# A change to a kernel

A Trainium2 kernel in Tile for eight cores. Each change is traced through the code before it is run; then its result is given, and at the end why.

## The inputs

From the reference program:

~~~python
D_MODEL = 1024
BATCH = 1
SEQ = 512
DEPTH = 2
CTX_LEN = 256
GRID_W = 64
Q_BLOCK = 128
ROPE_THETA = 10000.0
EPS = 1e-6
F_GROUPS = 4
F_GROUP_DIM = 128
F_WIDTH = F_GROUPS * F_GROUP_DIM
MLA_HEADS = 8
MLA_Q_RANK = 256
MLA_KV_RANK = 256
MLA_NOPE_DIM = 64
MLA_ROPE_DIM = 32
MLA_QK_DIM = MLA_NOPE_DIM + MLA_ROPE_DIM
MLA_V_DIM = 64
MLA_WIDTH = MLA_HEADS * MLA_V_DIM
GQA_HEADS = 8
GQA_KV_HEADS = 2
GQA_GROUP = GQA_HEADS // GQA_KV_HEADS
GQA_HEAD_DIM = 64
GQA_WIDTH = GQA_HEADS * GQA_HEAD_DIM
GQA_KV_WIDTH = GQA_KV_HEADS * GQA_HEAD_DIM
N_BRANCHES = 3
D_FF = 4 * D_MODEL
N_MOD = 6
KV_COLS = MLA_KV_RANK + MLA_ROPE_DIM + 2 * GQA_KV_WIDTH
KV_SPLITS = (MLA_KV_RANK, MLA_KV_RANK + MLA_ROPE_DIM, MLA_KV_RANK + MLA_ROPE_DIM + GQA_KV_WIDTH)
REST_SPLITS = (F_WIDTH, F_WIDTH + MLA_Q_RANK, F_WIDTH + MLA_Q_RANK + GQA_WIDTH)
IN_COLS = KV_COLS + F_WIDTH + MLA_Q_RANK + GQA_WIDTH + N_BRANCHES * D_MODEL
kernel_name = "hybrid_fourier_mla_gqa_dit_prefix"
def setup_float32(seed: int = 0) -> dict:
    key = jax.random.key(0)
    ks = iter(jax.random.split(key, 32))
    def nrm(shape, scale):
        return jax.random.normal(next(ks), shape, jnp.float32) * scale
    def gain(shape):
        return 1.0 + nrm(shape, 0.02)
    L, D = DEPTH, D_MODEL
    beta = (8.0 * DEPTH) ** -0.25
    return {
        "x": nrm((BATCH, SEQ, D), 1.0),
        "c": nrm((BATCH, D), 1.0),
        "ctx": nrm((BATCH, CTX_LEN, D), 1.0),
        "c_ctx": nrm((D,), 1.0),
        "w_ada": nrm((L, D, N_MOD * D), 0.5 * D ** -0.5),
        "b_ada": nrm((L, N_MOD * D), 0.01),
        "w_in": nrm((L, D, IN_COLS), D ** -0.5),
        "b_gate": nrm((L, N_BRANCHES * D), 0.01),
        "mla_q_g": gain((L, MLA_Q_RANK)),
        "mla_kv_g": gain((L, MLA_KV_RANK)),
        "w_uq": nrm((L, MLA_Q_RANK, MLA_HEADS * MLA_QK_DIM), MLA_Q_RANK ** -0.5),
        "w_uk": nrm((L, MLA_KV_RANK, MLA_HEADS * MLA_NOPE_DIM), MLA_KV_RANK ** -0.5),
        "w_uv": nrm((L, MLA_KV_RANK, MLA_HEADS * MLA_V_DIM), MLA_KV_RANK ** -0.5),
        "gqa_q_g": gain((L, GQA_HEAD_DIM)),
        "gqa_k_g": gain((L, GQA_HEAD_DIM)),
        "w_fo": nrm((L, F_WIDTH, D), F_WIDTH ** -0.5),
        "w_mo": nrm((L, MLA_WIDTH, D), MLA_WIDTH ** -0.5),
        "w_go": nrm((L, GQA_WIDTH, D), GQA_WIDTH ** -0.5),
        "w_o": nrm((L, D, D), beta * D ** -0.5),
        "ln1_g": gain((L, D)),
        "ln1_b": nrm((L, D), 0.02),
        "w1": nrm((L, D, D_FF), D ** -0.5),
        "w2": nrm((L, D_FF, D), beta * D_FF ** -0.5),
        "ln2_g": gain((L, D)),
        "ln2_b": nrm((L, D), 0.02),
    }
def setup_float32(seed=0):
    import zlib
    import numpy as np
    out = dict(_drawn_inputs(seed))
    spreads = {}
    factors = {'ctx': 8.0,
     'c_ctx': 5.103,
     'b_ada': 6.855,
     'b_gate': 8.0,
     'mla_q_g': 8.0,
     'mla_kv_g': 8.0,
     'w_uq': 8.0,
     'w_uk': 8.0,
     'w_uv': 2.696,
     'gqa_q_g': 8.0,
     'gqa_k_g': 8.0,
     'w_go': 2.734}
    for name, (base, spread) in spreads.items():
        noise = np.random.default_rng([zlib.crc32(name.encode()), seed]).standard_normal(out[name].shape)
        drawn = base * np.exp(spread * noise) if base else spread * noise
        out[name] = __import__('jax').numpy.asarray(drawn.astype(out[name].dtype))
    for name, factor in factors.items():
        out[name] = (out[name] * factor).astype(out[name].dtype)
    return out
def setup_inputs():
    return {k: jnp.asarray(v).astype(jnp.bfloat16) for k, v in setup_float32(0).items()}
~~~

## The kernel

This version passes the check below. Parts that the changes do not touch are left out, as marked.

~~~python
import numpy as np
import concourse.bass as bass
import concourse.tile as tile
from concourse import mybir
F32 = mybir.dt.float32
F16 = mybir.dt.float16
BF = mybir.dt.bfloat16
AF = mybir.ActivationFunctionType
OP = mybir.AluOpType
AX = mybir.AxisListType
CORE = ("core_a", "core_b", "hbm")
GROUPS = [list(range(8))]
NT = 96
EPS = 1e-6
ALPHA = 4.0 ** 0.25
def input_shard_spec():
    return {
        "x": (None, CORE, None),
        "ctx": (None, CORE, None),
        "w1": (None, None, CORE),
        "w2": (None, CORE, None),
        "w_ada": (None, None, CORE),
        "b_ada": (None, CORE),
    }
def _rope_tables():
    rows = np.repeat(np.arange(8), 64).astype(np.float64)
    cols = np.tile(np.arange(64), 8).astype(np.float64)
    def ang(d):
        n = d // 4
        fr = 10000.0 ** (-np.arange(n) / n)
        return np.concatenate([rows[:, None] * fr, cols[:, None] * fr], axis=-1)
# ... lines 32 to 41 left out
def _dft():
    def cs(n):
        i = np.arange(n)
        a = 2 * np.pi * ((i[:, None] * i[None, :]) % n) / n
        return np.cos(a) / np.sqrt(n), -np.sin(a) / np.sqrt(n)
    cd, sd = cs(128)
    dfeat = np.concatenate([cd, -sd], axis=1)
    c5, s5 = cs(512)
    c2, s2 = cs(256)
    fx = np.stack([c5, s5]).reshape(2, 8, 4, 16, 512).transpose(1, 3, 2, 0, 4).reshape(128, 4, 2, 512)
    fc = np.stack([c2, s2]).reshape(2, 8, 2, 16, 256).transpose(1, 3, 2, 0, 4).reshape(128, 2, 2, 256)
    return dfeat.astype(np.float16), fx.astype(np.float16), fc.astype(np.float16)
def kernel(tc, ins, outs):
    nc = tc.nc
    V, S, G, T, Y = nc.vector, nc.scalar, nc.gpsimd, nc.tensor, nc.sync
# ... lines 57 to 64 left out
    pid = Y.partition_id()
    def a2a_many(pairs, pattern="R P S F -> S P R F", kind="rearrange", sizes=None):
        dsts = [p[0] for p in pairs]
        with tc.collective(replica_groups=GROUPS, shared_outs=dsts, sems=1) as cc:
            (recv,) = cc.sems
            inc = 0
            for dst, src, *own in pairs:
                inc += cc.remote_dma_broadcast_einops(dst, src, remote_sem=recv,
                                                      **(own[0] if own else {kind: pattern, "sizes": sizes}))
            cc.wait_inc(recv, inc, acquire=dsts)
    def a2a(dst, src, *a, **k):
        a2a_many([(dst, src)], *a, **k)
    dep = mybir.DependencyInfo(mybir.DependencyClass.Sync, mybir.DependencyReason.DATA)
# ... lines 78 to 80 left out
    def hold(m):
        gate[:] = [m] * window[0]
    def wload(o, i):
        d = Y.dma_start(out=o, in_=i)
        if gate:
            tc.add_manual_dep(d.ins, gate.pop().ins.name, dep, reason="loads stay out of the exchange's way")
        if len(chain) >= window[0]:
            tc.add_manual_dep(d.ins, chain[-window[0]].ins.name, dep, reason="paced weight loads")
        chain.append(d)
    def wload_k(o, i, per=1):
        n = o.shape[1]
        for k in range(0, n, per):
            wload(o[:, k:k + per], i[:, k:k + per])
    def allg(dst, src, pattern="R p f -> S p R f"):
        a2a(dst, src, pattern, "repeat")
    with tc.sbuf_pool(name="const", bufs=1) as cp, \
# ... lines 97 to 99 left out
        def big(shape, dt=BF):
            return bigp.tile(shape, dt, name="bigw", tag="bigw")
        def ps2(shape, dt=F32):
            return pp.tile(shape, dt, name="ps2", tag="ps2", bufs=2)
        def ps1(shape, dt=F32):
            return pp.tile(shape, dt, name="ps1", tag="ps1", bufs=4)
        x = wp.tile([NT, 1024], F32, name="x0", tag="xres", bufs=2)
        xin = wp.tile([NT, 1024], BF, name="xin", tag="phase_small")
        Y.dma_start(out=xin[0:64, :], in_=ins["x"][0, :, :])
        crow = cp.tile([16, 128], BF, name="crow")
        S.dma_start(out=crow[0:8, :], in_=ins["c"][0, :].rearrange("(k p) -> k p", k=8))
        S.dma_start(out=crow[8:16, :], in_=ins["c_ctx"][:].rearrange("(k p) -> k p", k=8))
        S.dma_start(out=xin[64:96, :], in_=ins["ctx"][0, :, :])
        i32 = cp.tile([128, 128], F32, name="i32")
        G.dma_start(out=i32[:], in_=c_i32[:, :])
        brow = cp.tile([12, 128], BF, name="brow")
        bgrow = cp.tile([6, 128], BF, name="bgrow")
        adaw = {}
        def load_ada(l):
            adaw[l] = big([128, 8, 6, 128])
            wload_k(adaw[l][:], ins["w_ada"][l, :, :].rearrange("(k p) (j c) -> p k j c", p=128, j=6), 2)
# ... lines 121 to 126 left out
        i16 = cp.tile([128, 128], F16, name="i16")
        G.dma_start(out=i16[:], in_=c_i16[:, :])
        i16x = cp.tile([128, 128], F16, name="i16x")
        G.tensor_scalar(out=i16x[:], in0=i16[:], scalar1=16.0, scalar2=None, op0=OP.mult)
        ia = cp.tile([NT, NT], F32, name="ia")
        G.tensor_scalar(out=ia[:], in0=i32[0:NT, 0:NT], scalar1=ALPHA, scalar2=None, op0=OP.mult)
        rope = cp.tile([NT, 2, 96], F32, name="rope")
        Y.dma_start(out=rope[:], in_=c_rope[bass.ds(pid, 1), :, :, :].rearrange("o t a b -> (o t) a b"))
        dft_d = cp.tile([128, 256], F16, name="dft_d")
        dft_x = cp.tile([128, 4, 2, 512], F16, name="dft_x")
        dft_c = cp.tile([128, 2, 2, 256], F16, name="dft_c")
        epst = cp.tile([128, 1], F32, name="epst")
        V.memset(epst[:], EPS)
        e16 = cp.tile([16, 128], F32, name="e16")
        th0 = S.activation(out=e16[:], in_=crow[:], func=AF.Tanh, scale=0.5)
        pl = S.preload_act_table_set("natural_log_exp_and_others")
        tc.add_manual_dep(pl.ins, th0.ins.name, dep, reason="table after the tanh")
        region = tc.manual_schedule(engines={mybir.EngineType.DVE})
        region.__enter__()
        V.scalar_tensor_tensor(out=e16[:], in0=e16[:], scalar=1.0, in1=crow[:], op0=OP.add, op1=OP.mult)
        pc = ps1([128, 16])
        T.transpose(pc[:, 0:16], e16[:], i32[0:16, 0:16])
        sc_f = cp.tile([128, 16], F32, name="sc_f")
        sb = cp.tile([128, 18], F32, name="sb")
        V.tensor_scalar(out=sc_f[:, 0:16], in0=pc[:, 0:16], scalar1=0.5, scalar2=None, op0=OP.mult)
        sc_m = cp.tile([128, 2, 8, 2], BF, name="sc_m")
        scv = sc_f[:, 0:16].rearrange("p (q k) -> p k q", q=2)
        V.tensor_copy(out=sc_m[:, 0], in_=scv)
        V.tensor_tensor(out=sc_m[:, 1], in0=scv, in1=sc_m[:, 0], op=OP.subtract)
        V.tensor_copy(out=x[:], in_=xin[:])
        region.__exit__(None, None, None)
        def biases():
            bf_ = cp.tile([12, 128], F32, name="bf_")
            bgf = cp.tile([6, 128], F32, name="bgf")
            G.tensor_copy(out=bf_[:], in_=brow[:])
            G.tensor_copy(out=bgf[:], in_=bgrow[:])
            pb = ps1([128, 18])
            T.transpose(pb[:, 0:12], bf_[:], i32[0:12, 0:12])
            T.transpose(pb[:, 12:18], bgf[:], i32[0:6, 0:6])
            V.tensor_copy(out=sb[:, 0:12], in_=pb[:, 0:12])
            V.tensor_scalar(out=sb[:, 12:18], in0=pb[:, 12:18], scalar1=0.5, scalar2=None, op0=OP.mult)
# ... lines 168 to 170 left out
        def ada_mod(l):
            w = adaw[l]
            own = wp.tile([128, 6, 2], F32, name="ownT", tag="adaownT", bufs=2)
# ... lines 174 to 186 left out
            allm = wp.tile([128, 6, 8, 2], F32, name="modT", tag="modT", bufs=2)
# ... lines 188 to 193 left out
        def ada_gain(l, j):
            gb = wp.tile([128, 8, NT], F32, name="gb", tag="wa")
            for q, (a, b) in enumerate(((0, 64), (64, 96))):
                S.copy(out=gb[:, :, a:b], in_=modT[l, j][:, :, q:q + 1].broadcast_to([128, 8, b - a]))
            gm = wp.tile([NT, 8, 128], F32, name="gmod", tag="gmod%d" % j)
            for half in range(2):
                p = ps1([NT, 4, 128])
                for k in range(4):
                    T.transpose(p[:, k, :], gb[:, half * 4 + k, :], i32[:])
                S.copy(out=gm[:, half * 4:half * 4 + 4, :], in_=p[:])
            gmod[l, j] = gm
        def h8(ap, half):
            return ap[:, half * 4:(half + 1) * 4, :]
        def stats(xt, R):
            st = wp.tile([NT, 2, 6], F32, name="st", tag="st", bufs=2)
            for i in range(2):
                marks["stats"] = V.bn_stats(out=st[R, i, :], in_=xt[i][R, :])
            mv = wp.tile([NT, 2], F32, name="mv", tag="mv", bufs=2)
            V.bn_aggr(out=mv[R], in_=st[R])
            r = wp.tile([NT, 1], F32, name="rstd", tag="rstd", bufs=4)
            S.activation(out=r[R], in_=mv[R, 1:2], func=AF.Ln, bias=epst[R, :])
            S.activation(out=r[R], in_=r[R], func=AF.Exp, scale=-0.5)
            return mv, r
        def modulate(p, k0, o, sc, sh, parts):
            n = p.shape[1]
            for q, (a, b) in enumerate(parts):
                V.tensor_tensor(out=o[:, :, a:b], in0=p[:, :, a:b],
                                in1=sc[:, k0:k0 + n, q:q + 1].broadcast_to([128, n, b - a]), op=OP.mult)
            return [(a, b, sh[:, k0:k0 + n, q:q + 1].broadcast_to([128, n, b - a])) for q, (a, b) in enumerate(parts)]
        ada_mod(0)
        def load_norm(l, n):
            t = []
            for nm in "gb":
                w = wp.tile([NT, 1024], BF, name="ln" + nm, tag="ln" + nm)
                wload(w[:], ins["ln%d_%s" % (n, nm)][l:l + 1, :].broadcast_to([NT, 1024]))
                t.append(w)
            return t
        def layer(l, x):
# ... lines 232 to 250 left out
            wU = wUG[:, 0:3584].rearrange("p (k c) -> p k c", k=2)
            wG = wUG[:, 3584:3584 + 3072].rearrange("p (k b c) -> p k b c", k=8, b=3)
            for c0, nm, n in ((0, "w_uq", 768), (768, "w_uk", 512), (1280, "w_uv", 512)):
                wload(wU[:, :, c0:c0 + n], ins[nm][l, :, :].rearrange("(k p) c -> p k c", p=128))
            if not last:
                wload_k(wB[:, :, 288:800], win[:, :, 544:1056], 2)
            gv = wp.tile([NT, 640], BF, name="gv", tag="gv")
# ... lines 258 to 260 left out
            G.dma_start(out=gv[:, 576:640], in_=ins["gqa_k_g"][l:l + 1, :].broadcast_to([NT, 64]))
            if last:
                hold(marks["stats"])
            for b in range(3):
                wload(wG[:, :, b, :], win[:, :, 1824 + b * 1024:2848 + b * 1024][:, :, bass.ds(pid * 128, 128)])
            window[0] = 2
            if l == 0:
                G.dma_start(out=dft_d[:], in_=c_df[:, :])
            def rows64(nm, r):
                return ins[nm][l, r * 64:(r + 2) * 64, :].rearrange("(r p) c -> p r c", p=64)
            wGF = big([128, 8, 1024])
            def load_gf():
                if l == 0:
                    window[0] = 3
                    hold(marks["mpack"])
                    wload(dft_x[:, 0:2], c_fx[:, 0:2, :, :])
                    wload(dft_x[:, 2:4], c_fx[:, 2:4, :, :])
                    wload(dft_c[:], c_fc[:, :, :, :])
                    hold(marks["th"])
                else:
                    hold(marks["hh"])
                for r in range(0, 8, 2):
                    wload(wGF[0:64, r:r + 2, :], rows64("w_go", r))
                    wload(wGF[64:128, r:r + 2, :], rows64("w_fo", r))
            with tc.sbuf_pool(name="attn%d" % l, bufs=1) as ap:
                h = wp.tile([NT, 1024], F32, name="h", tag="wa")
                mv, r = stats([x[:, 0:512], x[:, 512:1024]], slice(0, NT))
                hh = ap.tile([128, 8, NT], F16, name="hh")
                hl = ap.tile([128, 8, NT], F16, name="hl")
# ... lines 290 to 293 left out
                for half in range(2):
                    p = ps1([128, 4, NT])
                    for j in range(4):
                        k = half * 4 + j
                        T.transpose(p[:, j, :], h[:, k * 128:(k + 1) * 128], i32[0:NT, 0:NT])
                    hm = ap.tile([128, 4, NT], F32, name="hm", tag="t9" if half else "t4")
                    for a, b, sh in modulate(p, half * 4, hm, modT[l, 1], modT[l, 0], [(0, 64), (64, 96)]):
                        V.tensor_tensor(out=hm[:, :, a:b], in0=hm[:, :, a:b], in1=sh, op=OP.add)
                    marks["hh"] = S.copy(out=hh[:, half * 4:half * 4 + 4, :], in_=hm[:])
                    V.tensor_tensor(out=hl[:, half * 4:half * 4 + 4, :], in0=hm[:],
                                    in1=hh[:, half * 4:half * 4 + 4, :], op=OP.subtract)
                ntg = 64 if last else NT
                hA = ap.tile([128, 8, 8, ntg], F16, name="hA")
                def gather_h():
                    allg(hA[:], hh[:, :, 0:ntg], "R p k t -> S p R k t") if last else \
                        allg(hA[:].rearrange("p r k t -> p r (k t)"), hh[:].rearrange("p k t -> p (k t)"))
                gather_h()
                if last:
                    load_gf()
                def proj(p, w, c0, n, two):
                    srcs = (hh, hl) if two else (hh,)
                    tot = 8 * len(srcs)
                    i = 0
                    for s in srcs:
                        for k in range(8):
                            T.matmul(p, s[:, k, :], w[:, k, c0:c0 + n], start=i == 0, stop=i == tot - 1)
                            i += 1
                cn = ap.tile([NT, 512], F32, name="cn", tag="t5")
                sq = ap.tile([NT, 512], F32, name="sq", tag="t2")
                pq = ps1([NT, 256])
                proj(pq[:], wA, 0, 256, True)
                pkv = ps1([NT, 288])
                proj(pkv[:], wB, 0, 288, True)
                ss = ap.tile([NT, 2], F32, name="ss")
                S.activation(out=sq[:, 0:256], in_=pq[:], func=AF.Square, scale=1.0 / 16, accum_out=ss[:, 0:1])
                S.activation(out=sq[:, 256:512], in_=pkv[:, 0:256], func=AF.Square, scale=1.0 / 16,
                             accum_out=ss[:, 1:2])
                rs = ap.tile([NT, 2], F32, name="rs")
                S.activation(out=rs[:], in_=ss[:], func=AF.Ln, bias=epst[0:NT, :])
                S.activation(out=rs[:], in_=rs[:], func=AF.Exp, scale=-0.5)
                nw = ap.tile([NT, 2], F32, name="nw")
                V.tensor_tensor(out=nw[:], in0=rs[:], in1=rs[:], op=OP.mult)
                V.scalar_tensor_tensor(out=nw[:], in0=ss[:], scalar=EPS, in1=nw[:], op0=OP.add, op1=OP.mult)
                V.tensor_scalar(out=nw[:], in0=nw[:], scalar1=-0.5, scalar2=1.5, op0=OP.mult, op1=OP.add)
                V.tensor_tensor(out=rs[:], in0=rs[:], in1=nw[:], op=OP.mult)
                V.tensor_scalar(out=rs[:, 0:1], in0=rs[:, 0:1], scalar1=96.0 ** -0.5, scalar2=None, op0=OP.mult)
                V.scalar_tensor_tensor(out=cn[:, 0:256], in0=pq[:], scalar=rs[:, 0:1], in1=gv[:, 0:256],
                                       op0=OP.mult, op1=OP.mult)
                V.scalar_tensor_tensor(out=cn[:, 256:512], in0=pkv[:, 0:256], scalar=rs[:, 1:2],
                                       in1=gv[:, 256:512], op0=OP.mult, op1=OP.mult)
                kr = ap.tile([NT, 32], F32, name="kr")
                krt = ap.tile([NT, 2, 32], F32, name="krt")
                V.tensor_tensor(out=krt[:], in0=pkv[:, 256:288].unsqueeze(1).broadcast_to([NT, 2, 32]),
                                in1=rope[:, :, 0:32], op=OP.mult)
                V.tensor_tensor(out=kr[:, 0:16], in0=krt[:, 0, 0:16], in1=krt[:, 1, 16:32], op=OP.subtract)
                V.tensor_tensor(out=kr[:, 16:32], in0=krt[:, 1, 0:16], in1=krt[:, 0, 16:32], op=OP.add)
                NG = 3 if hi2 else 2
                GP = 128 if hi2 else 64
                GD = BF if hi2 else F16
                gpack = ap.tile([128, 8, 3, NT], GD, name="gpack", tag="t6")
                gk = ap.tile([128, 8, 2, NT], GD, name="gk")
                gqx = ap.tile([128, 8, 64], GD, name="gqx")
                gqc = ap.tile([128, 8, 32], GD, name="gqc")
                pg = ps1([NT, 8, 64])
                proj(pg[:], wA, 256, 512, hi2)
                pk = ps1([NT, 256])
                if hi2:
                    proj(pk[:, 0:128], wA, 768, 128, True)
# ... lines 362 to 364 left out
                gt = ap.tile([NT, 2, 2, 64], F32, name="gt")
# ... lines 366 to 369 left out
                y = ap.tile([NT, 10, 64], F32, name="gy", tag="t1")
                ya = ap.tile([NT, 10, 64], F32, name="gya", tag="t2")
                yb = ap.tile([NT, 10, 64], F32, name="gyb", tag="t3")
                ss10 = ap.tile([NT, 10], F32, name="ss10")
                S.activation(out=ya[:, 0:8, :], in_=pg[:], func=AF.Square, scale=0.125)
                S.activation(out=ya[:, 8:10, :], in_=pk[:, 0:128].rearrange("p (a b) -> p a b", a=2),
                             func=AF.Square, scale=0.125)
                V.reduce_sum(out=ss10[:], in_=ya[:], axis=AX.X)
                S.activation(out=ss10[:], in_=ss10[:], func=AF.Ln, bias=epst[0:NT, :])
                S.activation(out=ss10[:], in_=ss10[:], func=AF.Exp, scale=-0.5)
                V.tensor_tensor(out=y[:, 0:8, :], in0=pg[:],
                                in1=ss10[:, 0:8].unsqueeze(2).broadcast_to([NT, 8, 64]), op=OP.mult)
# ... lines 382 to 388 left out
                V.tensor_tensor(out=y[:, :, 0:32], in0=ya[:, :, 0:32], in1=yb[:, :, 32:64], op=OP.subtract)
                V.tensor_tensor(out=y[:, :, 32:64], in0=yb[:, :, 0:32], in1=ya[:, :, 32:64], op=OP.add)
                vpack = ap.tile([NT, 8, 196], F16, name="vpack")
                fpack = ap.tile([NT, 8, 128], F16, name="fpack")
                vall = ap.tile([128, 6, 196], F16, name="vall")
                fall = ap.tile([128, 6, 128], F16, name="fall")
                for c0 in (64, 194):
                    V.memset(vpack[:, :, c0:c0 + 2], 1.0)
                for a in range(2):
                    S.copy(out=vpack[:, a * 4:a * 4 + 4, 130:194],
                           in_=pk[:, 128 + 64 * a:192 + 64 * a].unsqueeze(1).broadcast_to([NT, 4, 64]))
                def f_proj():
                    pf = ps2([128, 4, NT])
                    for j in range(4):
                        for k in range(8):
                            T.matmul(pf[:, j, :], wB[:, k, 288 + j * 128:288 + (j + 1) * 128], hh[:, k, :],
                                     start=k == 0, stop=k == 7)
                    ft = ap.tile([128, 4, NT], F16, name="ft")
                    S.copy(out=ft[:], in_=pf[:])
                    return ft
                def f_dft(ft):
                    pab = ps2([NT, 4, 256])
                    for j in range(4):
                        T.matmul(pab[:, j, :], ft[:, j, :], dft_d[:], start=True, stop=True)
                    for ab in range(2):
                        (S.copy if ab else V.tensor_copy)(
                            out=fpack[:, :, 64 * ab:64 * ab + 64].rearrange("p (g h) c -> p g h c", h=2),
                            in_=pab[:, :, ab * 128:(ab + 1) * 128].rearrange("p g (h c) -> p g h c", h=2))
                gsm = ap.tile([128, 8, ntg], F32, name="gsm")
                gso = ap.tile([128, 2, 8, ntg], F16, name="gso", tag="t9")
                gth = [ap.tile([128, 8, ntg], F32 if b == 1 else F16, name="gth%d" % b) for b in range(3)]
                gsend = [gso[:, 0], gsm[:], gso[:, 1]]
                def gate_of(b):
                    for q0, q1 in [(0, 64)] if last else [(0, 64), (64, 96)]:
                        p = ps1([128, 8, q1 - q0])
                        for k in range(8):
                            T.matmul(p[:], wG[:, k, b, :], hA[:, :, k, q0:q1], start=k == 0, stop=k == 7)
                        marks["th"] = S.activation(out=gsend[b][:, :, q0:q1], in_=p[:], func=AF.Tanh, scale=0.5,
                                                   bias=sb[:, 12 + 3 * l + b:13 + 3 * l + b])
                ch = ap.tile([128, 4, NT], F16, name="ch")
                cl = ap.tile([128, 4, NT], F16, name="cl")
                def lat_t():
                    pt = ps1([128, 4, NT])
                    for j in range(4):
                        T.transpose(pt[:, j, :], cn[:, j * 128:(j + 1) * 128], i32[0:NT, 0:NT])
                    S.copy(out=ch[:], in_=pt[:])
                    V.tensor_tensor(out=cl[:], in0=pt[:], in1=ch[:], op=OP.subtract)
                def up(p, c0, n, kk0, parts_, two=True):
                    for i, sp in ((0, ch), (1, cl)):
                        if i in parts_ and (two or i == 0):
                            for k in range(2):
                                T.matmul(p, sp[:, kk0 + k, :], wU[:, k, c0:c0 + n], start=i == 0 and k == 0,
                                         stop=i == int(two) and k == 1)
                def up_v():
                    puv = ps1([NT, 8, 64])
                    up(puv[:], 1280, 512, 2, (0, 1), hi2)
                    S.copy(out=vpack[:, :, 0:64], in_=puv[:])
                    if hi2:
                        V.tensor_tensor(out=vpack[:, :, 66:130], in0=puv[:], in1=vpack[:, :, 0:64], op=OP.subtract)
                    else:
                        V.memset(vpack[:, :, 66:130], 0.0)
                    a2a_many([(vall[:], vpack[:])], "R (t p) S f -> S (R p) t f", sizes={"t": 6})
                qf = ap.tile([NT, 8, 96], F32, name="qf", tag="t4")
                kf = ap.tile([NT, 8, 96], F32, name="kf", tag="t5")
                pu = {}
                def up_qk(parts_):
                    if 0 in parts_:
                        pu["q"] = ps2([NT, 2, 512])
                        pu["k"] = ps1([NT, 8, 64])
                    puq, puk = pu["q"], pu["k"]
                    for a in range(2):
                        up(puq[:, a, 0:384], a * 384, 384, 0, parts_)
                    up(puk[:], 768, 512, 2, parts_)
                    if 1 not in parts_:
                        return
                    ra = ap.tile([NT, 8, 32], F32, name="ra")
                    rb = ap.tile([NT, 8, 32], F32, name="rb")
                    pqv = puq[:, :, 0:384].rearrange("p a (b d) -> p a b d", b=4)
                    for a in range(2):
                        sl = slice(a * 4, a * 4 + 4)
                        S.copy(out=qf[:, sl, 0:64], in_=pqv[:, a, :, 0:64])
                        for dst, cs in ((ra, 0), (rb, 1)):
                            V.tensor_tensor(out=dst[:, sl, :], in0=pqv[:, a, :, 64:96],
                                            in1=rope[:, cs, 0:32].unsqueeze(1).broadcast_to([NT, 4, 32]), op=OP.mult)
                    V.tensor_tensor(out=qf[:, :, 64:80], in0=ra[:, :, 0:16], in1=rb[:, :, 16:32], op=OP.subtract)
                    V.tensor_tensor(out=qf[:, :, 80:96], in0=rb[:, :, 0:16], in1=ra[:, :, 16:32], op=OP.add)
                    S.copy(out=kf[:, :, 0:64], in_=puk[:])
                    S.copy(out=kf[:, :, 64:96], in_=kr[:].unsqueeze(1).broadcast_to([NT, 8, 32]))
                def gqa_t():
                    pkt = ps1([64, 2, NT])
                    for hd in range(2):
                        T.transpose(pkt[:, hd, :], y[:, 8 + hd, :], i32[0:NT, 0:NT])
# ... lines 481 to 499 left out
                    pairs = [(gqx[gr], gpack[gr, :, 0, 0:64]),
                             (gk[gr, :, 0:NG - 1, :].rearrange("p r s t -> p r (s t)"),
                              gpack[gr, :, 1:NG, :].rearrange("p r s t -> p r (s t)"))]
                    if not last:
                        pairs.append((gqc[gr], gpack[gr, :, 0, 64:96]))
                    a2a_many(pairs)
                mpack = ap.tile([NT, 8, 4, NT], BF, name="mpack", tag="t7")
                mk = ap.tile([NT, 8, 2, NT], BF, name="mk")
                mqx = ap.tile([NT, 2, 8, 64], BF, name="mqx")
                mqc = ap.tile([NT, 2, 8, 32], BF, name="mqc")
                def mla_t(src, sl):
                    p = ps2([NT, 2, 512])
                    for hd in range(8):
                        T.transpose(p[:, hd // 4, (hd % 4) * NT:(hd % 4 + 1) * NT], src[:, hd, :], i32[0:NT, 0:NT])
                    for a in range(2):
                        pv = p[:, a, 0:384].rearrange("p (b t) -> p b t", b=4)
                        marks["mpack"] = S.copy(out=mpack[:, a * 4:a * 4 + 4, sl, :], in_=pv)
                        V.tensor_tensor(out=mpack[:, a * 4:a * 4 + 4, sl + 1, :], in0=pv,
                                        in1=mpack[:, a * 4:a * 4 + 4, sl, :], op=OP.subtract)
                def mla_send():
                    pairs = [(mqx[:, i], mpack[:, :, i, 0:64]) for i in range(2)]
                    pairs.append((mk[:].rearrange("p r s t -> p r (s t)"),
                                  mpack[:, :, 2:4, :].rearrange("p r s t -> p r (s t)")))
                    if not last:
                        pairs += [(mqc[:, i], mpack[:, :, i, 64:96]) for i in range(2)]
                    a2a_many(pairs)
                with tc.manual_schedule(engines={mybir.EngineType.PE}):
                    if last:
                        ft = f_proj()
                        lat_t()
                        gate_of(1)
                        up_v()
                        up_qk((0, 1))
                        gqa_t()
                        gate_of(0)
                        mla_t(kf, 2)
                        mla_t(qf, 0)
                        f_dft(ft)
                    else:
# ... lines 539 to 544 left out
                        mla_t(qf, 0)
                        gate_of(1)
                        f_dft(ft)
                        gate_of(0)
                    mla_send()
                def gate_send():
                    pl = S.preload_act_table_set("natural_log_exp_and_others")
                    tc.add_manual_dep(pl.ins, marks["th"].ins.name, dep, reason="table after the tanh")
                    a2a_many([(fall[:], fpack[:], {"rearrange": "R (t p) S f -> S (R p) t f", "sizes": {"t": 6}})] +
                             [(gth[b][:], gsend[b]) for b in (1, 0, 2)])
                if not last:
                    load_gf()
                if last:
                    hold(marks["mpack"])
                wM = big([128, 8, 1024])
                for r in range(0, 8, 2):
                    wload(wM[0:64, r:r + 2, :], rows64("w_mo", r))
                    if hi2:
                        wload(wM[64:128, r:r + 2, :], rows64("w_mo", r))
                nt_ = 64 if last else NT
                nqt = 4 if last else 6
                otok = ap.tile([128, 2, 6, 128], F16, name="otok", tag="t4")
                opk = [ap.tile([128, 8, nt_], F16, name="opk%d" % i, tag=("t6", "t9")[i]) for i in range(2)]
                oall = [ap.tile([128, 8, nt_], F16, name="oall%d" % i, tag=("t3", "t7")[i]) for i in range(2)]
                z = ap.tile([128, 8, NT], F32, name="z", tag="t1")
                zhl = ap.tile([128, 2, 8, NT], F16, name="zhl", tag="t5")
                zh, zl = zhl[:, 0], zhl[:, 1]
                if last:
                    V.memset(otok[:, 1, 0:4, 64:128], 0.0)
                po = {}
                def score(mla, qt):
                    ctxq = qt >= 4
                    qs = slice((qt % 4) * 128, (qt % 4) * 128 + 128)
                    if mla:
                        q4 = (mqc if ctxq else mqx)[:].rearrange("p s r t -> p s (r t)")
                        terms = [(q4[:, a, qs], mk, b, 96) for a, b in ((0, 0), (1, 0), (0, 1))]
                    else:
                        q3 = (gqc if ctxq else gqx)[:].rearrange("p r t -> p (r t)")
                        terms = [(q3[0:GP, qs], gk, b, GP) for b in range(NG - 1)]
                    psc = ps2([128, 8, 128])
                    if ctxq:
                        pv = psc[:, 0:2, :].rearrange("p a b -> p (a b)").rearrange("p (r t) -> p r t", r=8)
                        outs_ = [(pv, slice(0, 8), slice(64, 96))]
                    else:
                        pv = psc[:, :, 0:96]
                        outs_ = [(psc[:, h * 4:h * 4 + 4, 0:96], slice(h * 4, h * 4 + 4), slice(0, 96))
                                 for h in range(2)]
                    for o, rr, tt in outs_:
                        for i, (q, src, sl, rows) in enumerate(terms):
                            T.matmul(o, q, src[0:rows, rr, sl, tt], start=i == 0, stop=i == len(terms) - 1)
                    nt = 2 if ctxq else 6
                    nm = ap.tile([128, 1], F32, name="nm", tag="nm", bufs=4)
                    V.tensor_reduce(out=nm[:], in_=pv, axis=AX.XY, op=OP.max, negate=True)
                    return pv, nm
                def expo(mla, qt, pv, nm):
                    nt = 2 if qt >= 4 else 6
                    pr = ap.tile([128, 768], F16, name="pr", tag="pr", bufs=2)
                    S.activation(out=pr[:, 0:nt * 128].rearrange("p (t r j) -> p r t j", t=nt, r=8),
                                 in_=pv.rearrange("p r (t j) -> p r t j", t=nt), func=AF.Exp, bias=nm[:])
                    return pr
                def flip(mla, qt, pr):
                    nt = 2 if qt >= 4 else 6
                    ppt = ps1([128, 6, 128], F16)
                    for t in range(nt):
                        T.transpose(ppt[:, t, :], pr[:, t * 128:(t + 1) * 128], i16[:])
                    ptr = ap.tile([128, 6, 128], F16, name="ptr", tag="ptr", bufs=2)
                    if not mla and qt % 2 == 1:
                        S.copy(out=ptr[:, 0:nt, :], in_=ppt[:, 0:nt, :])
                    else:
                        V.tensor_copy(out=ptr[:, 0:nt, :], in_=ppt[:, 0:nt, :])
                    return ptr
                def weigh(mla, qt, ptr):
                    ctxq = qt >= 4
                    nt = 2 if ctxq else 6
                    if qt == 0:
                        po[mla] = ps1([128, 6, 65])
                    vo = 4 if ctxq else 0
                    cols = ((0, 65), (66, 64))[:2 if hi2 else 1] if mla else ((130, 65),)
# ... lines 623 to 628 left out
                def normalize(mla, q0, q1):
                    n = q1 - q0
                    p = po[mla]
                    rsum = ap.tile([128, 4], F32, name="rsum", tag="rsum", bufs=2)
                    V.reciprocal(out=rsum[:, 0:n], in_=p[:, q0:q1, 64])
                    rb_ = rsum[:, 0:n].unsqueeze(2).broadcast_to([128, n, 64])
                    blk = otok[:, int(mla), q0:q1, :]
                    if mla and hi2:
                        of = ap.tile([128, 4, 64], F32, name="of", tag="of")
                        V.tensor_tensor(out=of[:, 0:n, :], in0=p[:, q0:q1, 0:64], in1=rb_, op=OP.mult)
                        S.copy(out=blk[:, :, 0:64], in_=of[:, 0:n, :])
                        V.tensor_tensor(out=blk[:, :, 64:128], in0=of[:, 0:n, :], in1=blk[:, :, 0:64], op=OP.subtract)
                    else:
                        V.tensor_tensor(out=blk[:, :, 0:64], in0=p[:, q0:q1, 0:64], in1=rb_, op=OP.mult)
                pfx = {}
                def fourier(i):
                    if i == 0:
                        pfx[0] = ps1([128, 6, 64])
                    w, vo, nt = (dft_x, 0, 4) if i < 4 else (dft_c, 4, 2)
                    c = slice((i % 4) * 128, (i % 4) * 128 + 128)
                    for t in range(nt):
                        for ab in range(2):
                            T.matmul(pfx[0][:, i, :], w[:, t, ab, c], fall[:, vo + t, 64 * ab:64 * ab + 64],
                                     start=t == 0 and ab == 0, stop=t == nt - 1 and ab == 1)
                    if i == nqt - 1:
                        S.copy(out=otok[:, 0, 0:nqt, 64:128], in_=pfx[0][:, 0:nqt, :])
                def send_o(i):
                    p = ps1([128, 6, 128], F16)
                    for q in range(nqt):
                        T.transpose(p[:, q, :], otok[:, i, q, :], i16[:])
                    marks["opk"] = S.copy(out=opk[i][:, :, 0:64], in_=p[:, 0:4, :].rearrange("p q (r t) -> p (q r) t", r=2))
                    if not last:
                        V.tensor_copy(out=opk[i][:, :, 64:96], in_=p[:, 4:6, :].rearrange("p q (r t) -> p (q r) t", r=4))
                    a2a(oall[i][:], opk[i][:])
                pbr = {}
                wO = big([128, 8, 1024])
                def load_o():
                    hold(marks["opk"])
                    wload_k(wO, ins["w_o"][l, :, :].rearrange("(k p) c -> p k c", p=128))
                    return load_norm(l, 1)
                def branches(half, part):
                    if part == 0:
                        pbr[half] = ps1([128, 4, nt_]), ps1([128, 4, nt_])
                    pgq, pff = pbr[half]
                    for j in (0, 1) if part == 0 else (2, 3):
                        c = slice((half * 4 + j) * 128, (half * 4 + j + 1) * 128)
                        for r in range(8):
                            T.matmul(pgq[:, j, :], wGF[0:64, r, c], oall[0][0:64, r, :], start=r == 0, stop=r == 7)
                            T.matmul(pff[:, j, :], wGF[64:128, r, c], oall[0][64:128, r, :], start=r == 0, stop=r == 7)
                    if part == 0:
                        return
                    hs = slice(half * 4, half * 4 + 4)
                    zt = ap.tile([128, 4, NT], F32, name="zt", tag="t2")
                    V.scalar_tensor_tensor(out=z[:, hs, 0:nt_], in0=gth[0][:, hs, 0:nt_], scalar=1.0, in1=pff[:],
                                           op0=OP.add, op1=OP.mult)
                    V.scalar_tensor_tensor(out=zt[:, :, 0:nt_], in0=gth[2][:, hs, 0:nt_], scalar=1.0, in1=pgq[:],
                                           op0=OP.add, op1=OP.mult)
                    V.tensor_tensor(out=z[:, hs, 0:nt_], in0=z[:, hs, 0:nt_], in1=zt[:, :, 0:nt_], op=OP.add)
                ENG = mybir.EngineType
                with tc.manual_schedule(engines={ENG.PE, ENG.DVE, ENG.Activation}):
                    tiles = [(m, q) for m in (False, True) for q in range(nqt)]
                    prs, ptrs = {}, {}
                    N = len(tiles)
                    def after(i):
                        m, q = tiles[i]
                        if q == 3:
                            normalize(m, 0, 4)
                        if q == 5:
                            normalize(m, 4, 6)
                    early = [score(*tiles[0])]
                    gate_of(2)
                    gate_send()
                    for i in range(N + 2):
                        if i < N:
                            sc_ = early.pop(0) if early else score(*tiles[i])
                            prs[i] = expo(*tiles[i], *sc_)
                        if 0 <= i - 2:
                            weigh(*tiles[i - 2], ptrs[i - 2])
                            after(i - 2)
                        if 0 <= i - 1 < N:
                            ptrs[i - 1] = flip(*tiles[i - 1], prs[i - 1])
                        if i >= 2:
                            for q in range(2 * i - 4, min(nqt, 2 * i - 2)):
                                fourier(q)
                        if i == nqt + 1:
                            send_o(0)
                            lgb1 = load_o()
                        if i == N:
                            branches(0, 0)
                    branches(0, 1)
                    send_o(1)
                    branches(1, 0)
                    branches(1, 1)
                    ada_gain(l, 2)
                    mr = slice(0, 128 if hi2 else 64)
                    pms = []
                    for half in range(2):
                        pm = ps2([128, 4, nt_])
                        for j in range(4):
                            c = slice((half * 4 + j) * 128, (half * 4 + j + 1) * 128)
                            for r in range(8):
                                T.matmul(pm[:, j, :], wM[mr, r, c], oall[1][mr, r, :], start=r == 0, stop=r == 7)
                        hs = slice(half * 4, half * 4 + 4)
                        zt = ap.tile([128, 4, NT], F32, name="zt", tag="t2")
                        z_ = V.scalar_tensor_tensor(out=zt[:, :, 0:nt_], in0=gth[1][:, hs, 0:nt_], scalar=1.0,
                                                    in1=pm[:], op0=OP.add, op1=OP.mult)
                        if half == 0:
                            marks["z"] = z_
                        if hi2:
                            V.tensor_tensor(out=z[:, hs, 0:nt_], in0=z[:, hs, 0:nt_], in1=zt[:, :, 0:nt_], op=OP.add)
                            S.copy(out=zh[:, hs, 0:nt_], in_=z[:, hs, 0:nt_])
                            V.tensor_tensor(out=zl[:, hs, 0:nt_], in0=z[:, hs, 0:nt_], in1=zh[:, hs, 0:nt_],
                                            op=OP.subtract)
                        else:
                            V.tensor_tensor(out=zh[:, hs, 0:nt_], in0=z[:, hs, 0:nt_], in1=zt[:, :, 0:nt_], op=OP.add)
                    pmx = [ps2([NT, 512]) for n in range(2)]
                    srcs = (zh, zl) if hi2 else (zh,)
                    for half in range(2):
                        for n in range(2):
                            for i, sz in enumerate(srcs):
                                for k in range(half * 4, half * 4 + 4):
                                    T.matmul(pmx[n][0:nt_, :], sz[:, k, 0:nt_], wO[:, k, n * 512:(n + 1) * 512],
                                             start=i == 0 and k == 0, stop=i == len(srcs) - 1 and k == 7)
            hold(marks["z"])
            if l == 0:
# ... lines 754 to 760 left out
            R = slice(0, 64) if last else slice(0, NT)
            nr = 64 if last else NT
            def post(t, lgb, final=False):
                lg, lb = lgb
                mv, r = stats(t, R)
                if final:
                    xa = [fp.tile([64, 8, 512], BF, name="xa%d" % n) for n in range(2)]
                    with tc.collective(replica_groups=GROUPS, shared_outs=[a[:] for a in xa], sems=2) as cc:
                        sems = list(cc.sems)
                        incs = []
                        for n in range(2):
                            cs = slice(n * 512, (n + 1) * 512)
                            o = fp.tile([64, 512], F32, name="of%d" % n)
                            ob = fp.tile([64, 512], BF, name="ob%d" % n)
                            V.scalar_tensor_tensor(out=o[:], in0=t[n][R, :], scalar=mv[R, 0:1], in1=lg[R, cs],
                                                   op0=OP.subtract, op1=OP.mult)
                            V.scalar_tensor_tensor(out=ob[:], in0=o[:], scalar=r[R], in1=lb[R, cs],
                                                   op0=OP.mult, op1=OP.add)
                            incs.append(cc.remote_dma_broadcast_einops(xa[n][:], ob[:], remote_sem=sems[n],
                                                                       repeat="R p f -> S p R f"))
                        for n in range(2):
                            cc.wait_inc(sems[n], incs[n], acquire=[xa[n][:]])
                    for n, q in ((0, Y), (1, S)):
                        q.dma_start(out=out[0, :, n * 512:(n + 1) * 512].rearrange("(r p) f -> p r f", r=8), in_=xa[n][:])
                    return None
                o = wp.tile([NT, 1024], F32, name="xn", tag="xres", bufs=2)
                for n in range(2):
# ... lines 788 to 795 left out
            t = wp.tile([NT, 1024], F32, name="t", tag="wa")
# ... lines 797 to 804 left out
            with tc.sbuf_pool(name="ffn%d" % l, bufs=1) as fp:
                h2f = fp.tile([NT, 1024], F16, name="h2f")
# ... lines 807 to 817 left out
                for q, (a, b) in enumerate(parts):
                    n = b - a
                    hm = fp.tile([128, 8, n], F32, name="hm2_%d" % q)
                    hT = fp.tile([128, 8, n], F16, name="hT%d" % q)
# ... lines 822 to 825 left out
                    hA[q] = fp.tile([128, 8, 8, n], F16, name="hA%d" % q)
                    hTs[q] = hT
                with tc.collective(replica_groups=GROUPS, shared_outs=[hA[q][:] for q in hA], sems=len(parts)) as cc:
# ... lines 829 to 832 left out
                    for q in hA:
                        cc.wait_inc(sems[q], incs[q], acquire=[hA[q][:]])
                if l == 0:
                    ada_mod(1)
                u = fp.tile([128, 4, 8, nt_], F16, name="u")
                for q, (a, b) in enumerate(parts):
                    n = b - a
                    for m in range(4):
# ... lines 841 to 845 left out
                        rl = fp.tile([128, 8, 64], F16, name="rl", tag="rl", bufs=2)
# ... lines 847 to 851 left out
                def second(m0, m1):
                    part = fp.tile([128, 8, m1 - m0, nt_], F16, name="part%d" % m0)
                    pk_ = fp.tile([128, 8, m1 - m0, nt_], F16, name="rv%d" % m0)
# ... lines 855 to 869 left out
                def total(i):
                    m0, m1 = pieces[i]
                    for m in range(m0, m1):
                        for r_ in range(8):
                            T.matmul(py[m // 4][0:nt_, m % 4 * 128:(m % 4 + 1) * 128], got[i][:, r_, m - m0, :], i16x[:],
                                     start=False, stop=r_ == 7 and m % 4 == 3)
# ... lines 876 to 889 left out
~~~

## The check

Each version is built for the chip and then run in the instruction-level simulator with its race detector on. The run must end, and the outputs must be finite and agree with the reference within bounds. A version can fail by a data race, a semaphore race, a deadlock, NaN or inf, wrong values, a read of memory that it has not written, or a refusal by the build. The simulator fills memory that was never written with NaN and refuses most reads of bytes that still belong to an earlier tile. Tile gives a tile its slot at its first write; tiles of one tag take their slots in the order in which the code first writes them, while other ready work may be reordered; a deadlock over slots is found when the kernel is built.

## Change 1, to the kernel above

~~~diff
--- before.py
+++ after.py
@@ -303,7 +303,7 @@
                     V.tensor_tensor(out=hl[:, half * 4:half * 4 + 4, :], in0=hm[:],
                                     in1=hh[:, half * 4:half * 4 + 4, :], op=OP.subtract)
                 ntg = 64 if last else NT
-                hA = ap.tile([128, 8, 8, ntg], F16, name="hA")
+                hA = ap.tile([128, 8, 8, ntg], F16, name="hA", tag="hA")
                 def gather_h():
                     allg(hA[:], hh[:, :, 0:ntg], "R p k t -> S p R k t") if last else \
                         allg(hA[:].rearrange("p r k t -> p r (k t)"), hh[:].rearrange("p k t -> p (k t)"))
@@ -418,11 +418,15 @@
                 gso = ap.tile([128, 2, 8, ntg], F16, name="gso", tag="t9")
                 gth = [ap.tile([128, 8, ntg], F32 if b == 1 else F16, name="gth%d" % b) for b in range(3)]
                 gsend = [gso[:, 0], gsm[:], gso[:, 1]]
+                late = ap.tile([128, 8, ntg], F32, name="late")
+                def gate_mm(b, q0, q1):
+                    p = ps1([128, 8, q1 - q0])
+                    for k in range(8):
+                        T.matmul(p[:], wG[:, k, b, :], hA[:, :, k, q0:q1], start=k == 0, stop=k == 7)
+                    return p
                 def gate_of(b):
                     for q0, q1 in [(0, 64)] if last else [(0, 64), (64, 96)]:
-                        p = ps1([128, 8, q1 - q0])
-                        for k in range(8):
-                            T.matmul(p[:], wG[:, k, b, :], hA[:, :, k, q0:q1], start=k == 0, stop=k == 7)
+                        p = gate_mm(b, q0, q1)
                         marks["th"] = S.activation(out=gsend[b][:, :, q0:q1], in_=p[:], func=AF.Tanh, scale=0.5,
                                                    bias=sb[:, 12 + 3 * l + b:13 + 3 * l + b])
                 ch = ap.tile([128, 4, NT], F16, name="ch")
@@ -551,7 +555,9 @@
                     pl = S.preload_act_table_set("natural_log_exp_and_others")
                     tc.add_manual_dep(pl.ins, marks["th"].ins.name, dep, reason="table after the tanh")
                     a2a_many([(fall[:], fpack[:], {"rearrange": "R (t p) S f -> S (R p) t f", "sizes": {"t": 6}})] +
-                             [(gth[b][:], gsend[b]) for b in (1, 0, 2)])
+                             [(gth[b][:], gsend[b]) for b in (1, 0)])
+                def gate_late():
+                    S.activation(out=gsend[2], in_=late[:], func=AF.Tanh, scale=0.5, bias=sb[:, 14 + 3 * l:15 + 3 * l])
                 if not last:
                     load_gf()
                 if last:
@@ -659,8 +665,11 @@
                     marks["opk"] = S.copy(out=opk[i][:, :, 0:64], in_=p[:, 0:4, :].rearrange("p q (r t) -> p (q r) t", r=2))
                     if not last:
                         V.tensor_copy(out=opk[i][:, :, 64:96], in_=p[:, 4:6, :].rearrange("p q (r t) -> p (q r) t", r=4))
-                    a2a(oall[i][:], opk[i][:])
+                    a2a_many([(oall[i][:], opk[i][:])] + ([(gth[2][:], gsend[2])] if i else []))
+                    if i:
+                        S.preload_act_table_set("natural_log_exp_and_others")
                 pbr = {}
+                yg = ap.tile([128, 8, NT], F32, name="yg", tag="hA")
                 wO = big([128, 8, 1024])
                 def load_o():
                     hold(marks["opk"])
@@ -678,12 +687,9 @@
                     if part == 0:
                         return
                     hs = slice(half * 4, half * 4 + 4)
-                    zt = ap.tile([128, 4, NT], F32, name="zt", tag="t2")
                     V.scalar_tensor_tensor(out=z[:, hs, 0:nt_], in0=gth[0][:, hs, 0:nt_], scalar=1.0, in1=pff[:],
                                            op0=OP.add, op1=OP.mult)
-                    V.scalar_tensor_tensor(out=zt[:, :, 0:nt_], in0=gth[2][:, hs, 0:nt_], scalar=1.0, in1=pgq[:],
-                                           op0=OP.add, op1=OP.mult)
-                    V.tensor_tensor(out=z[:, hs, 0:nt_], in0=z[:, hs, 0:nt_], in1=zt[:, :, 0:nt_], op=OP.add)
+                    S.copy(out=yg[:, hs, 0:nt_], in_=pgq[:])
                 ENG = mybir.EngineType
                 with tc.manual_schedule(engines={ENG.PE, ENG.DVE, ENG.Activation}):
                     tiles = [(m, q) for m in (False, True) for q in range(nqt)]
@@ -695,9 +701,9 @@
                             normalize(m, 0, 4)
                         if q == 5:
                             normalize(m, 4, 6)
-                    early = [score(*tiles[0])]
-                    gate_of(2)
                     gate_send()
+                    early = [score(*tiles[0]), score(*tiles[1])]
+                    lx = gate_mm(2, 0, 64)
                     for i in range(N + 2):
                         if i < N:
                             sc_ = early.pop(0) if early else score(*tiles[i])
@@ -713,7 +719,13 @@
                         if i == nqt + 1:
                             send_o(0)
                             lgb1 = load_o()
+                        if i == 0:
+                            S.copy(out=late[:, :, 0:64], in_=lx[:])
+                        if i == 1 and not last:
+                            lc = gate_mm(2, 64, 96)
+                            S.copy(out=late[:, :, 64:96], in_=lc[:])
                         if i == N:
+                            gate_late()
                             branches(0, 0)
                     branches(0, 1)
                     send_o(1)
@@ -730,6 +742,9 @@
                                 T.matmul(pm[:, j, :], wM[mr, r, c], oall[1][mr, r, :], start=r == 0, stop=r == 7)
                         hs = slice(half * 4, half * 4 + 4)
                         zt = ap.tile([128, 4, NT], F32, name="zt", tag="t2")
+                        V.scalar_tensor_tensor(out=yg[:, hs, 0:nt_], in0=gth[2][:, hs, 0:nt_], scalar=1.0,
+                                               in1=yg[:, hs, 0:nt_], op0=OP.add, op1=OP.mult)
+                        V.tensor_tensor(out=z[:, hs, 0:nt_], in0=z[:, hs, 0:nt_], in1=yg[:, hs, 0:nt_], op=OP.add)
                         z_ = V.scalar_tensor_tensor(out=zt[:, :, 0:nt_], in0=gth[1][:, hs, 0:nt_], scalar=1.0,
                                                     in1=pm[:], op0=OP.add, op1=OP.mult)
                         if half == 0:
~~~

### Trace

1. Hunks in order.
 - `hA` gets tag "hA".
 - `late` is added ([128, 8, ntg] F32). `gate_mm` is split out of `gate_of` and uses one ps1 bank.
 - `gate_send` exchanges `fall`, `gth[1]` and `gth[0]` only. `gate_late` does the Tanh of `late` into `gsend[2]`, which is `gso[:, 1]` on tag "t9".
 - `send_o(1)` also carries `gth[2]` on the same receive semaphore, then preloads a table set.
 - `yg` is added on tag "hA". `branches` copies `pgq` to `yg` and drops its `zt` on "t2".
 - The loop head becomes `gate_send`, two scores, then `lx`. `late` is filled at i = 0 and i = 1, and `gate_late` runs at i = N.
 - The final half loop applies `gth[2]` to `yg` and adds the result to `z`.

2. The "hA" slot. `hA` is 8·8·96·2 = 12288 bytes and `yg` is 8·96·4 = 3072, so the slot keeps its size. Is `hA` still read when `yg` is first written? Its last reads are `lx = gate_mm(2, 0, 64)` and `lc = gate_mm(2, 64, 96)` at i = 1. The first write of `yg` is in `branches(0, 1)`, after the loop. Nothing `lc` needs depends on `yg`, so the slot passes over cleanly. `late` adds 3072 bytes; the whole total cannot be formed from the printed lines.

3. Does every byte of `late` have a writer? With l = 0, ntg = 96: `late[:, :, 0:64]` comes from `lx` at i = 0, and 64:96 from `lc` at i = 1. In the last layer ntg = 64 and the first copy covers all of it. `gate_late` reads it at i = N, which is 12 in layer 0 and 8 in the last layer. The bias column 14 + 3l equals the old 12 + 3l + b with b = 2. The shapes [128, 8, ntg] agree on both sides, and every byte is written first.

4. PSUM tag ps2, two slots. `early` holds scores 0 and 1, one slot each. At i = 0 and i = 1 the list is popped and `expo` reads the scores. At i = 2, score(2) needs tile 0's slot, whose readers (the max and `expo(0)`) stand earlier in program order. No instruction ahead of them needs score(2). From i = 2 on there is at most one new score per trip, as in the old loop.

5. PSUM tag ps1, four slots. `lx` is held until its copy at i = 0. At i = 1, `flip(0)` takes one and `lc` another, and `lc` is copied in the same trip. From i = 2: `po[False]`, `pfx[0]` and the flip tiles. At i = N: `po[True]`, the last flip tile, `pgq` and `pff`, four in all. In `branches(0, 1)` pff is read by the DVE and `pgq` by `S.copy`, which frees both before `branches(1, 0)` asks for two more. ACT's earlier instructions there, `gate_late` and the `normalize` copy, do not need those later banks. No bank cycle appears; the printed part of `weigh` shows `po` taken only at qt == 0.

6. Activation tables. `gate_send` now preloads after `marks["th"]`, which is the Tanh of `gate_of(0)`, the last gate before the loop. `gate_late` follows `expo` of tile N-1 in ACT order, so no Exp in the loop comes after it. The preload in `send_o(1)` names no dependency, but `manual_schedule` covers Activation, so it stays behind the Tanh. The Trainium skill's ScalarE page says the compiler back end places a load before any activation that needs one, so the preload affects speed rather than values.

7. Tag "t9", one slot: `hm` (half 1), then `gso`, then `opk[1]`. In `send_o(1)` the first write of `opk[1]` is `marks["opk"] = S.copy(out=opk[i][:, :, 0:64], ...)`. Before the change both reads of `gso` were sent in `gate_send`, ahead of that copy. Now `(gth[2][:], gsend[2])` reads `gso[:, 1]` in the `a2a_many` written after it. Is this a cycle? The copy waits for `gso` to be released, and the release waits for the `gsend[2]` send.

8. Following that send backwards: its source needs `gate_late`, which stands earlier on ACT and does not need `opk[1]`. Its destination `gth[2]` has its own tag. The collective also shares `oall[1]` on "t7", whose earlier holder `mpack` was last read by `mla_send`. So by data the send can go before the copy. The only obstacle would be a fixed order between the two sends, since the `opk[1]` send is written first. `manual_schedule` fixes PE, DVE and Activation. The sends are remote DMAs, and no printed line puts the `opk[1]` send ahead of the other. Ready work may be reordered, and the `gsend[2]` send becomes ready once `gate_late` has run. The cycle does not close on printed lines. It would close if the collective kept its sends in written order, and the Trainium skill does not say.

9. Semaphore of that exchange. `inc` sums both sends' returns and `cc.wait_inc(recv, inc, acquire=dsts)` waits for the total, acquiring both destinations. Either send order meets the same full count, so `gth[2]` is complete when acquired. The pattern default "R P S F -> S P R F" suits `gsend[2]` at [128, 8, ntg], F16 to F16.

10. Arithmetic. Old: z = (g0+1)·pff + (g2+1)·pgq, then plus (g1+1)·pm. New: `branches` writes (g0+1)·pff to `z` and `pgq` to `yg`. The final loop makes `yg` = (g2+1)·yg, adds it to `z`, then adds the `pm` term. Each half 0:4 and 4:8 is written by `branches(0, 1)` or `branches(1, 1)` before it is read. When `hi2` is false, `zh` = z + zt is formed after the `yg` addition. The sum is the same.

11. Operands and neighbours. `S.copy` reads PSUM and writes SBUF. The two new DVE operations read SBUF tiles that start at partition 0, so no quadrant differs. The removed `zt` leaves "t2" to `sq`, `ya` and the later `zt`. `wG` is read until i = 1; `wM`, should it use that weight slot, is first needed by matmuls after the loop, and `lc` does not depend on it.

12. Forecast. Buffers, banks, counts and arithmetic hold. The riskiest new access is the `gsend[2]` send reading `gso` after `opk[1]`'s first write on the same "t9" slot. It closes only because `gate_late` precedes the copy and the send needs nothing from `opk[1]`, so it may issue first. A build-time slot deadlock is the main alternative. A pass is expected, with limited confidence.

Verdict before the run: it passes the check (chance of passing: 54 in 100).

### Result

The version deadlocked.

~~~text
concourse.bass_interp.DeadlockException: Deadlock detected!
Tile opk1_713 (needed by I-1198, InstTensorCopy from kernel.py::665) is waiting for a slot of tag 't9' of pool 'attn0' (bufs=1); all of that tag's slots are held by gso_485.
If the tiles on a line above must be live at the same time, raise bufs= for their tag or give some of them another tag.
Core 0, ins I-1199, InstTensorCopy from kernel.py::667 deadlocked waiting for instruction I-1198, InstTensorCopy from kernel.py::665 to complete in instruction I-1199
Core 0, ins I-1202, InstRemoteDMABroadcastHostgenTriggerAnt from kernel.py::72 deadlocked waiting for instruction I-1199, InstTensorCopy from kernel.py::667 to complete in instruction I-1202
Core 0, ins I-1202, InstRemoteDMABroadcastHostgenTriggerAnt from kernel.py::72 deadlocked waiting for instruction I-1198, InstTensorCopy from kernel.py::665 to complete in instruction I-1202
Core 0, ins I-1203, InstRemoteDMABroadcastHostgenTriggerAnt from kernel.py::72 deadlocked waiting for instruction I-1202, InstRemoteDMABroadcastHostgenTriggerAnt from kernel.py::72 to start in instruction I-1203
Core 0, ins I-1204, InstRemoteWaitInc from kernel.py::74 deadlocked waiting for instruction I-1202, InstRemoteDMABroadcastHostgenTriggerAnt from kernel.py::72 to complete in instruction I-1204
Core 0, ins I-1204, InstRemoteWaitInc from kernel.py::74 deadlocked waiting for instruction I-1203, InstRemoteDMABroadcastHostgenTriggerAnt from kernel.py::72 to complete in instruction I-1204
Core 0, ins I-1205, InstLoadActFuncSet from kernel.py::670 deadlocked waiting for instruction I-1198, InstTensorCopy from kernel.py::665 to start in instruction I-1205
Core 0, ins I-1272, InstTensorScalarPtr from kernel.py::690 deadlocked waiting for instruction I-1199, InstTensorCopy from kernel.py::667 to start in instruction I-1272
Core 0, ins I-1273, InstTensorCopy from kernel.py::692 deadlocked waiting for instruction I-1205, InstLoadActFuncSet from kernels/tile_own_
~~~

## Trying a fix

Step 8's dismissed branch is the fault: I-1203, the `gsend[2]` send, waits for I-1202, the `opk[1]` send, to start; I-1202 needs I-1198, which waits for `gso_485` on 't9'. The repair moves that source to "t2", idle until the final `zt`; the message is cut after I-1273.

~~~diff
--- before.py
+++ after.py
@@ -416,7 +416,8 @@
                             in_=pab[:, :, ab * 128:(ab + 1) * 128].rearrange("p g (h c) -> p g h c", h=2))
                 gsm = ap.tile([128, 8, ntg], F32, name="gsm")
-                gso = ap.tile([128, 2, 8, ntg], F16, name="gso", tag="t9")
+                gso = ap.tile([128, 8, ntg], F16, name="gso", tag="t9")
+                gs2 = ap.tile([128, 8, ntg], F16, name="gs2", tag="t2")
                 gth = [ap.tile([128, 8, ntg], F32 if b == 1 else F16, name="gth%d" % b) for b in range(3)]
-                gsend = [gso[:, 0], gsm[:], gso[:, 1]]
+                gsend = [gso[:], gsm[:], gs2[:]]
                 late = ap.tile([128, 8, ntg], F32, name="late")
                 def gate_mm(b, q0, q1):
~~~

`gso` is now last read by `gate_send`, so `opk[1]` can take "t9" before either late send. `gs2` is written after `ya` is finished, and the next `zt` comes after `send_o(1)`; its 1536 bytes fit below the 2560 of `ya`. `zt` waits for a send that needs nothing from it. A left-out user of "t2", or a PSUM, table or space fault behind this deadlock, remains possible but less likely than a pass. Chance of passing: 82 in 100.

The patched version passed the check.

The pass confirms that the cycle over "t9" is gone; the patched version was not run on a chip. It cures the fault for the check and keeps the late gate and its place in the second exchange. It gives up the shared two-half `gso`, and the first final `zt` must now wait for the `gs2` send. "idle until the final `zt`" is too broad: `sq` and `ya` use "t2" earlier.

## Why change 1 failed

A single-slot tag passes on only after its old tile's last read, and here that read was a send that could not start before the send of the tag's next tile. The second half of this rule, that the later send of the exchange waits for the earlier one to start, comes from the message; the list puts `opk[1]` first. Before the change `gate_send` made both reads of `gso`, ahead of the first write of `opk[1]`.

On a chip. The build stops while the instructions are being ordered, so no program exists and nothing reaches a chip.

The trace in hindsight. Step 8 went wrong. Step 7 had the cycle: "The copy waits for `gso` to be released, and the release waits for the `gsend[2]` send." Step 8 dismissed it with "no printed line puts the `opk[1]` send ahead of the other" and let the second send overtake the first. It took "Ready work may be reordered" to cover two sends of one collective, without support.

The printed loop `for dst, src, *own in pairs:` issues the pairs in list order inside one `tc.collective`, with `opk[1]` first. Step 8 even named the condition under which the cycle closes, and step 12 still forecast a pass because the send "may issue first". The list order, with an earlier "t9" tile read only after the first write of the next, was reason enough to rate the deadlock as the likelier outcome; that the second send may not start before the first was settled only by the message.

Steps 7 and 8 decide the case, and of these step 7 holds. The patched version keeps the list order and still passes, because its late source no longer holds "t9".

To carry over. When a change moves a tile's last read into a later exchange, check whether the code first writes the next tile on the same single-slot tag before that read. If it does, the slots deadlock when the read waits for anything that needs that write. Where both are sources of one collective, take the sends to start in list order.
